# A change to a kernel

A Trainium2 kernel in Tile. Each change is traced through the code before it is run; then its result is given, and at the end why.

## The inputs

From the reference program:

~~~python
D_MODEL = 1024
BATCH = 1
SEQ = 256
DEPTH = 1
MEM_LEN = 256
POOL_WIDTH = D_MODEL // 2
POOL_WINDOWS = (2, 4, 8, 16)
POOL_GROUP = POOL_WIDTH // len(POOL_WINDOWS)
ATTN_WIDTH = D_MODEL - POOL_WIDTH
ATTN_HEAD_DIM = 64
ATTN_HEADS = ATTN_WIDTH // ATTN_HEAD_DIM
IN_WIDTH = POOL_WIDTH + 3 * ATTN_WIDTH
MOBA_BLOCK = 256
MOBA_TOPK = 3
Q_CHUNK = 16
XATTN_HEADS = 4
XATTN_HEAD_DIM = D_MODEL // XATTN_HEADS
D_FF = -(-8 * D_MODEL // (3 * 256)) * 256
DEEPNORM_ALPHA = (2.0 * DEPTH) ** 0.25
DEEPNORM_BETA = (8.0 * DEPTH) ** -0.25
LN_EPS = 1e-5
kernel_name = "hymba_pool_moba_deepnorm_layer"
_drawn_inputs = setup_inputs
def setup_inputs(seed: int = 0) -> dict:
    key = jax.random.key(seed)
    ks = jax.random.split(key, 20)
    f32 = jnp.float32
    nrm = lambda k, shape, s: jax.random.normal(k, shape, f32) * s
    L, D = DEPTH, D_MODEL
    return {
        "x": nrm(ks[0], (BATCH, SEQ, D), 1.0),
        "mem": nrm(ks[1], (BATCH, MEM_LEN, D), 1.0),
        "w_in": nrm(ks[2], (L, D, IN_WIDTH), D ** -0.5),
        "w_pool": nrm(ks[3], (L, len(POOL_WINDOWS), POOL_GROUP, POOL_GROUP), POOL_GROUP ** -0.5),
        "pool_scale": 1.0 + nrm(ks[4], (L, POOL_WIDTH), 0.02),
        "w_out": nrm(ks[5], (L, D, D), D ** -0.5 * DEEPNORM_BETA),
        "ln1_g": 1.0 + nrm(ks[6], (L, D), 0.02),
        "ln1_b": nrm(ks[7], (L, D), 0.02),
        "w_xq": nrm(ks[8], (L, D, D), D ** -0.5),
        "w_xkv": nrm(ks[9], (L, D, 2 * D), D ** -0.5),
        "w_xo": nrm(ks[10], (L, D, D), D ** -0.5 * DEEPNORM_BETA),
        "ln2_g": 1.0 + nrm(ks[11], (L, D), 0.02),
        "ln2_b": nrm(ks[12], (L, D), 0.02),
        "w_gate": nrm(ks[13], (L, D, D_FF), D ** -0.5),
        "w_up": nrm(ks[14], (L, D, D_FF), D ** -0.5),
        "w_down": nrm(ks[15], (L, D_FF, D), D_FF ** -0.5 * DEEPNORM_BETA),
        "ln3_g": 1.0 + nrm(ks[16], (L, D), 0.02),
        "ln3_b": nrm(ks[17], (L, D), 0.02),
    }
def setup_inputs(seed=0):
    import zlib
    import numpy as np
    out = dict(_drawn_inputs(seed))
    spreads = {}
    factors = {'pool_scale': 8.0,
     'ln1_b': 2.761,
     'ln2_g': 2.728,
     'ln2_b': 2.769,
     'ln3_g': 2.861,
     'ln3_b': 2.874}
    for name, (base, spread) in spreads.items():
        noise = np.random.default_rng([zlib.crc32(name.encode()), seed]).standard_normal(out[name].shape)
        drawn = base * np.exp(spread * noise) if base else spread * noise
        out[name] = __import__('jax').numpy.asarray(drawn.astype(out[name].dtype))
    for name, factor in factors.items():
        out[name] = (out[name] * factor).astype(out[name].dtype)
    return out
~~~

## The kernel

This version passes the check below.

~~~python
from contextlib import ExitStack
import concourse.bass as bass
import concourse.tile as tile
from concourse import mybir
from concourse.masks import make_identity
from concourse._compat import with_exitstack
F32 = mybir.dt.float32
F32R = mybir.dt.float32r
AF = mybir.ActivationFunctionType
OP = mybir.AluOpType
AX = mybir.AxisListType
P = 128
D = 1024
S = 256
T = S // P
KD = D // P
CW = 256
HD = 64
XH = 4
DFF = 2816
FB = DFF // P
NFC = DFF // CW
WINDOWS = (2, 4, 8, 16)
PADW = 16
ALPHA = 2.0 ** 0.25
EPS = 1e-5
NEG = -3.0e38
RAW_BUFS, W_BUFS, LATE_BUFS = 7, 8, 2
A8_BUFS = 11
PR_BUFS = 6
BUSY = 7
DOWN = (1, 2, 0, 3, 4, 5, 6, 7, 8, 9, 10)
SEVEN = (1, 2, 3, 4, 5, 6, 7)
LAST = DOWN[-3:]
ALL = slice(None)
CUT = 640
def r32(t):
    return t.bitcast(F32)
class Stream:
    def __init__(self, nc, raw_pool, pool):
        self.nc, self.raw_pool, self.pool = nc, raw_pool, pool
        self.pairs, self.corner = {}, {}
        self.src, self.raws, self.tiles, self.homes = [], [], [], []
        self.loads, self.splits = {}, {}
        self.used, self.held = 0, True
        self.pace, self.asked = 1, 0
        self.cuts, self.casts = {}, {}
        self.late, self.ahead = None, W_BUFS
    def add(self, src, parts=2):
        n = src.shape[1] // parts
        first = len(self.src)
        self.src += [src[:, i * n:(i + 1) * n, :] for i in range(parts)]
        return range(first, len(self.src))
    def add_pair(self, upper, lower):
        first = len(self.src)
        self.src += [upper, lower, None]
        for i in range(3):
            self.pairs[first + i] = (first, i)
        return range(first, first + 3)
    def before(self, number, load):
        self.loads.setdefault(number, []).append(load)
    def before_split(self, number, split):
        self.splits.setdefault(number, []).append(split)
    def fetch(self, upto, queue):
        while len(self.raws) < min(upto, len(self.src)):
            i = len(self.raws)
            for load in self.loads.pop(i, []):
                load()
            src = self.src[i]
            sums = i in self.pairs and self.pairs[i][1] == 2
            if i < len(self.homes):
                raw = self.homes[i]
            else:
                raw = self.raw_pool.tile(self.shape(i), F32, tag="raw", name=f"w{i}r")
            if src is not None:
                for s, q in self.cuts.get(i, [(slice(None), queue)]):
                    q.dma_start(raw[:, :, s], src[:, :, s])
            elif sums:
                upper, lower = self.src[i - 2:i]
                h = upper.shape[2] // 2
                self.nc.sync.dma_start(raw[:, :, :h], upper[:, :, h:])
                self.nc.sync.dma_start(raw[:, :, h:], lower[:, :, h:])
                self.nc.gpsimd.dma_start(raw, upper, accum_op=OP.add)
            self.raws.append(raw)
    def shape(self, i):
        return list((self.src[i - 1] if self.src[i] is None else self.src[i]).shape)
    def widen(self, pool):
        self.late, self.ahead = (len(self.tiles), pool), W_BUFS + LATE_BUFS
    def fetch_ahead(self):
        while len(self.raws) < len(self.src):
            i, done = len(self.raws), len(self.tiles)
            waiting = [j for j in range(len(self.homes), i)
                       if (self.pairs[j][0] + 2 if j in self.pairs else j) >= done]
            if len(waiting) >= RAW_BUFS:
                break
            self.fetch(i + 1, self.nc.sync)
    def prepare_pair(self, i, hi, lo):
        nc = self.nc
        first, step = self.pairs[i]
        self.fetch(first + 3, nc.sync)
        x, y, z = self.raws[first:first + 3]
        h = x.shape[2] // 2
        (x1, x2), (y1, y2), (z1, z2) = [(a[:, :, :h], a[:, :, h:]) for a in (x, y, z)]
        sub = nc.vector.tensor_sub
        if step == 0:
            own = self.corner[first] = self.own(first)
            nc.scalar.copy(own[:, 0:1, :], x1)
            nc.scalar.copy(hi, y)
            sub(own[:, 1:2, :], x1, r32(own[:, 0:1, :]))
            nc.vector.tensor_add(x2, y2, z1)
            sub(lo, y, r32(hi))
        elif step == 1:
            nc.scalar.copy(hi, z)
            nc.vector.tensor_add(x1, y1, x2)
            sub(lo, z, r32(hi))
        else:
            nc.scalar.copy(hi, x)
            sub(lo, x, r32(hi))
    def prepare(self, upto, eng=None):
        nc = self.nc
        while len(self.tiles) < min(upto, len(self.src)):
            i = len(self.tiles)
            src = self.src[i]
            for split in self.splits.pop(i, []):
                split()
            self.fetch(i + 1, nc.sync)
            raw = self.raws[i]
            shape = self.shape(i)
            pool = self.pool
            if self.late and (i - self.late[0]) % self.ahead < LATE_BUFS:
                pool = self.late[1]
            hi = pool.tile(shape, F32R, tag="hi", name=f"w{i}h")
            lo = pool.tile(shape, F32R, tag="lo", name=f"w{i}l")
            if i in self.pairs:
                self.prepare_pair(i, hi, lo)
                self.tiles.append((hi, lo))
                self.fetch_ahead()
                continue
            for group in self.casts.get(i, [[slice(None)]]):
                for s in group:
                    nc.scalar.copy(hi[:, :, s], raw[:, :, s])
                s = slice(group[0].start, group[-1].stop)
                (eng or nc.vector).tensor_sub(lo[:, :, s], raw[:, :, s], r32(hi[:, :, s]))
            self.tiles.append((hi, lo))
            self.fetch_ahead()
    def next(self):
        if not self.held:
            self.prepare(min(self.used + self.ahead, len(self.tiles) + 1))
    def get(self, numbers, k):
        n = self.src[numbers[0]].shape[1]
        self.prepare(numbers[k // n] + 1)
        self.asked += 1
        if not self.held and self.asked % self.pace == 0:
            self.prepare(min(self.used + self.ahead, len(self.tiles) + 1))
        return self.parts_of(numbers, k)
    def parts_of(self, numbers, k):
        n = self.src[numbers[0]].shape[1]
        hi, lo = self.tiles[numbers[k // n]]
        return hi[:, k % n, :], lo[:, k % n, :]
    def rows(self, numbers):
        return sum(self.src[i].shape[1] for i in numbers)
    def done(self, numbers, k):
        n = self.src[numbers[0]].shape[1]
        if k % n == n - 1:
            self.used += 1
@with_exitstack
def decoder_layer(
    ctx: ExitStack, tc: tile.TileContext, x, x_t, mem_t, w_qkv, w_u, w_pool, w_out,
    ln1_g, ln1_b, w_xq, w_xk, w_xkv, w_xo, ln2_g, ln2_b, w_gu, w_down, ln3_g, ln3_b, out,
):
    nc = tc.nc
    cp = ctx.enter_context(tc.tile_pool(name="const", bufs=1))
    rp = ctx.enter_context(tc.tile_pool(name="raw", bufs=RAW_BUFS, side="right"))
    wp = ctx.enter_context(tc.tile_pool(name="weights", bufs=W_BUFS))
    ap = ctx.enter_context(tc.tile_pool(name="acts", bufs=A8_BUFS))
    sp = ctx.enter_context(tc.tile_pool(name="small", bufs=3))
    pa = ctx.enter_context(tc.tile_pool(name="pacc", bufs=4, space=bass.MemoryType.PSUM))
    pb = ctx.enter_context(tc.tile_pool(name="pmisc", bufs=4, space=bass.MemoryType.PSUM))
    ctx.enter_context(tc.manual_schedule())
    early = ctx.enter_context(ExitStack())
    ep = early.enter_context(tc.tile_pool(name="early", bufs=1))
    def a8(name, dt=F32):
        return ap.tile([P, KD, S], dt, tag="a8", name=name)
    def bank(name):
        return pb.tile([P, 512], F32, tag="b", name=name)
    def accbank(name):
        return pa.tile([P, 512], F32, tag="acc", name=name)
    ws = Stream(nc, rp, wp)
    def cols(w, c):
        return ws.add(w[c])
    def rows(w, k0, c0, nk=1, width=D):
        return ws.add(w[k0 * P:(k0 + nk) * P, c0:c0 + width].rearrange("(k p) n -> p k n", p=P), 1)
    def block(w, at, shape):
        j, n = shape
        return w[at:at + P * j * n].rearrange("(p j n) -> p j n", p=P, j=j)
    c_qk = []
    for k in range(KD):
        if k < 3:
            first = [ws.add(block(w_qkv, (2 * k + j) * P * 512, (1, 512)), 1)[0] for j in range(2)]
            c_qk.append(range(first[0], first[1] + 1))
        else:
            c_qk.append(ws.add(block(w_qkv, k * P * 1024, (2, 512)), 1))
    c_v = [ws.add(block(w_qkv, (KD + i) * P * 1024, (2, 512)), 1) for i in range(KD // 2)]
    ws.cuts[0] = [(slice(0, 256), nc.scalar), (slice(256, 512), nc.scalar)]
    ws.casts[0] = [[slice(0, 128), slice(128, 256)], [slice(256, 512)]]
    c_u = [cols(w_u, c) for c in range(2)]
    c_xk = [cols(w_xk, c) for c in range(4)]
    c_mix = [rows(w_out, k, 0) for k in range(KD)]
    c_xv = [rows(w_xkv, k, D) for k in range(KD)]
    c_xq = [cols(w_xq, c) for c in range(4)]
    c_xo = [rows(w_xo, k, 0) for k in range(KD)]
    c_gu = [ws.add(w_gu[c], 4) for c in range(NFC)]
    c_dn = {}
    for c in DOWN:
        tiles = [w_down[k * P:(k + 1) * P, :].rearrange("(k p) n -> p k n", p=P) for k in (2 * c, 2 * c + 1)]
        c_dn[c] = ws.add_pair(*tiles) if c in SEVEN else [ws.add(w, 1)[0] for w in tiles]
    ws.own = lambda i: sp.tile([P, 2, 512], F32R, tag="pair", bufs=3, name=f"w{i}c")
    xt = ap.tile([P, T, D], F32, tag="a8", name="xt")
    class Both:
        def __init__(self, name):
            self.tiles = [ap.tile([P, KD // 2, 2, S], F32R, tag="a8", name=f"{name}{i}") for i in range(2)]
        def parts(self, k, n, ts=ALL):
            t, j = self.tiles[k // 4], k % 4
            return t[:, j:j + n, 0, ts], t[:, j:j + n, 1, ts]
        def pair(self, k, ts=ALL):
            t, j = self.tiles[k // 4], k % 4
            return t[:, j, 0, ts], t[:, j, 1, ts]
        def both(self, k):
            return self.tiles[k // 4][:, k % 4].rearrange("p a s -> p (a s)")
    xT, mT = Both("xT"), Both("mT")
    def load_x():
        nc.sync.dma_start(xt, x.rearrange("(t p) d -> p t d", p=P))
    xr = a8("xr")
    home = [ap.tile([P, 4, 512], F32, tag="a8", name=f"wr{i}") for i in range(2)]
    ws.homes = [home[0][:, n:n + 1, :] for n in range(4)]
    ws.homes += [home[1][:, 0:1, :], home[1][:, 1:2, :], home[1][:, 2:4, :]]
    def load_xt(k, n=2):
        nc.sync.dma_start(xr[:, k:k + n, :], block(x_t, k * P * S, (n, S)))
    def split_xt(k, n=2):
        split(*xT.parts(k, n), xr[:, k:k + n, :])
    mr = []
    def load_mem():
        mr.append(a8("mr"))
        nc.sync.dma_start(mr[0], mem_t)
    def split_mem(k):
        split(*mT.parts(k, 4), mr[0][:, k:k + 4, :])
    pool_w = ep.tile([P, 4 * P + 4], F32, name="pool_w")
    psc = pool_w[:, 4 * P:]
    def load_pool():
        nc.sync.dma_start(pool_w, w_pool)
    gb, gbs = {}, {}
    def load_norm(tag, i, v):
        def load():
            if i not in gbs:
                gbs[i] = ap.tile([P, 2, D], F32, tag="a8", name=f"gb{i}")
            gb[tag, i] = gbs[i][:, "gb".index(tag), :]
            nc.sync.dma_start(gb[tag, i], v[None, :].to_broadcast([P, D]))
        return load
    ws.before(c_v[3][0], load_mem)
    ws.before(c_xk[1][0], load_pool)
    ws.before(c_mix[0][0], load_x)
    ws.before(c_xq[2][0], load_norm("g", 2, ln2_g))
    ws.before(c_xo[0][0], load_norm("b", 2, ln2_b))
    ws.before(c_dn[LAST[0]][0], load_norm("g", 3, ln3_g))
    ws.before(c_dn[LAST[0]][1], load_norm("b", 3, ln3_b))
    ident = cp.tile([P, P], F32, name="ident")
    make_identity(nc, ident)
    ident_r = cp.tile([P, P], F32R, name="ident_r")
    nc.vector.tensor_copy(ident_r, ident)
    tri = ep.tile([P, S], F32, name="tri")
    nc.gpsimd.memset(tri, 0.0)
    nc.gpsimd.affine_select(
        out=tri[:, P:], in_=tri[:, P:], compare_op=OP.is_ge, fill=NEG, base=0,
        pattern=[[-1, P]], channel_multiplier=1,
    )
    cnt = ep.tile([P, PADW], F32, name="cnt")
    nc.gpsimd.iota(cnt, pattern=[[1, PADW]], base=1, channel_multiplier=0,
                   allow_small_or_imprecise_dtypes=True)
    mhalf = cp.tile([P, 32], F32, name="mhalf")[:, 0:1]
    nc.vector.memset(mhalf, -0.5)
    upad = ep.tile([P, 4, PADW + S], F32, name="upad")
    nc.vector.memset(upad[:, :, :PADW], 0.0)
    fac = ep.tile([P, 4, PADW], F32, name="fac")
    def three(ps, w, y, start, stop, part=False):
        (wa, wb), (ya, yb) = w, y
        nc.tensor.matmul(ps, wa, ya, start=start, stop=False, skip_group_check=part)
        nc.tensor.matmul(ps, wa, yb, start=False, stop=False, skip_group_check=part)
        nc.tensor.matmul(ps, wb, ya, start=False, stop=stop, skip_group_check=part)
    def pair(hl, *ix):
        return hl[0][ix], hl[1][ix]
    def proj_both(pss, numbers, yT, group=KD):
        for k0 in range(0, KD, group):
            for k in range(k0, k0 + group):
                hi, _ = ws.get(numbers, k)
                for b, ps in enumerate(pss):
                    nc.tensor.matmul(ps, hi[:, b * P:(b + 1) * P], yT.both(k), start=k == 0, stop=False,
                                     skip_group_check=True)
                yield
            for k in range(k0, k0 + group):
                _, lo = ws.parts_of(numbers, k)
                for b, ps in enumerate(pss):
                    nc.tensor.matmul(ps[:, S:], lo[:, b * P:(b + 1) * P], yT.pair(k)[0], start=False,
                                     stop=k == KD - 1, skip_group_check=True)
                ws.done(numbers, k)
                if ws.pace == 1:
                    ws.next()
                yield
    def proj_n(pss, numbers, yT, last=True):
        for k in range(KD):
            for t, ps in pss.items():
                three(ps, yT.pair(k, slice(t * P, (t + 1) * P)), ws.get(numbers, k), k == 0, k == KD - 1)
            if last:
                ws.done(numbers, k)
            yield
    def proj_rows(acc, chunks, get, pieces, first, last, free, again=False):
        last_k = sum(ws.rows(numbers) for numbers in chunks) - 1
        k0 = 0
        for numbers in chunks:
            nk = ws.rows(numbers)
            for t in sorted({piece[0] for piece in pieces}):
                for j in range(nk):
                    k = k0 + j
                    y = pair(get(k), ALL, slice(t * P, (t + 1) * P))
                    hi, lo = ws.get(numbers, j)
                    for piece in pieces:
                        if piece[0] == t:
                            s = slice(*piece[1:])
                            three(acc[piece], y, (hi[:, s], lo[:, s]), first and k == 0, last and k == last_k,
                                  again)
                    if free and t == pieces[-1][0]:
                        ws.done(numbers, j)
                    yield
            k0 += nk
    def run(gen, n=None):
        while n is None or n > 0:
            if next(gen, gen) is gen:
                return False
            n = None if n is None else n - 1
        return True
    def split(h, l, ps):
        nc.scalar.copy(h, ps)
        nc.vector.tensor_sub(l, ps, r32(h))
    def split_scaled(h, l, ps, scale):
        nc.scalar.mul(h, ps, scale)
        nc.vector.scalar_tensor_tensor(l, ps, scale, r32(h), op0=OP.mult, op1=OP.subtract)
    def transpose_tok(dst, tok, t, k0):
        ps = bank("tp")
        for k in range(4):
            nc.tensor.transpose(ps[:, k * P:(k + 1) * P], tok[:, (k0 + k) * P:(k0 + k + 1) * P], ident)
        ts = slice(t * P, (t + 1) * P)
        split(*dst.parts(k0, 4, ts), ps.rearrange("p (k t) -> p k t", k=4))
    qkT = a8("qkT")
    qT, kT = qkT[:, 0:4, :], qkT[:, 4:8, :]
    def keep_busy(n):
        ps = bank("busy")
        spark = nc.const_aps.tensor(0.0, [P, P], F32)
        for _ in range(n):
            nc.tensor.matmul(ps[:, :P], spark, spark, start=True, stop=True)
    qk = [accbank(f"pqk{i}").rearrange("p (f t) -> p f t", f=2) for i in range(4)]
    def keep_qk(i):
        dst = qkT[:, 2 * i:2 * i + 2, :]
        if i == 0:
            nc.scalar.mul(dst, qk[i], HD ** -0.5)
        elif i == 1:
            nc.vector.tensor_scalar(dst, qk[i], HD ** -0.5, None, op0=OP.mult)
        elif i == 2:
            nc.scalar.copy(dst, qk[i])
        else:
            nc.vector.tensor_copy(dst, qk[i])
    def product_qk(k):
        x_hi, x_lo = xT.pair(k)
        for j in range(2):
            hi, lo = ws.get(c_qk[k], j)
            halves = (2 * j, 2 * j + 1)
            order = [(i, f, hi, y) for i in halves for f in range(2) for y in (x_hi, x_lo)]
            order += [(i, f, lo, x_hi) for i in halves for f in range(2)]
            if k == j == 0:
                order = [(i, f, w, y) for i in halves for w, y in ((hi, x_hi), (hi, x_lo), (lo, x_hi))
                         for f in range(2)]
            for i, f, w, y in order:
                c = 2 * (i % 2) + f
                nc.tensor.matmul(qk[i][:, f, :], w[:, c * P:(c + 1) * P], y,
                                 start=k == 0 and f == 0 and w is hi and y is x_hi,
                                 stop=k == KD - 1 and w is lo, skip_group_check=True)
                if k == KD - 1 and w is lo and f == 1:
                    keep_qk(i)
            ws.done(c_qk[k], j)
    keep_busy(BUSY)
    for k in range(2, KD, 2):
        ws.before_split(c_qk[k][0], lambda k=k: split_xt(k))
    load_xt(0, 1)
    ws.fetch(2, nc.sync)
    load_xt(1, 1)
    ws.fetch(4, nc.sync)
    load_xt(2)
    ws.fetch(7, nc.sync)
    load_xt(4)
    ws.fetch(9, nc.sync)
    load_xt(6)
    for g, w in enumerate(WINDOWS):
        nc.vector.tensor_scalar(fac[:, g, :], cnt, float(w), 1.0 / w, op0=OP.min, op1=OP.mult)
    nc.vector.reciprocal(fac, fac)
    x0_hi, x0_lo = xT.pair(0)
    nc.vector.tensor_copy(x0_hi, xr[:, 0, :])
    nc.vector.tensor_sub(x0_lo, xr[:, 0, :], r32(x0_hi))
    ws.prepare(2)
    split_xt(1, 1)
    ws.held = False
    for k in range(KD):
        ws.held = k >= 6
        product_qk(k)
    ws.held = False
    def exps(dst, src, mx, sign=1.0):
        sm = sp.tile([P, 2], F32, name="sm", bufs=6)
        for j in range(2):
            nc.scalar.activation(dst[:, j, :], src[:, j, :], AF.Exp, bias=mx[:, j:j + 1], scale=sign,
                                 accum_out=sm[:, j:j + 1])
        return sm
    def scaled(dst, sm):
        nc.vector.reciprocal(sm, sm)
        for j in range(2):
            nc.vector.tensor_scalar(dst[:, j, :], dst[:, j, :], sm[:, j:j + 1], None, op0=OP.mult)
    def negmax(src):
        mx = sp.tile([P, 2], F32, name="mx", bufs=6)
        nc.vector.tensor_reduce(mx, src, op=OP.max, axis=AX.X, negate=True)
        return mx
    probs = {}
    def scores(hq, t):
        w = (t + 1) * P
        pss = [bank(f"ps{j}").rearrange("p (h s) -> p h s", h=2) for j in range(2)]
        for h in range(2):
            for j in range(2):
                hs = slice(j * HD, (j + 1) * HD)
                hp = 2 * hq + h
                nc.tensor.matmul(pss[j][:, h, :w], qT[hs, hp, t * P:(t + 1) * P], kT[hs, hp, :w],
                                 start=True, stop=True)
        todo = []
        for j in range(2):
            pr = sp.tile([P, 2, S], F32, name="pr", bufs=PR_BUFS)[:, :, :w]
            mx = sp.tile([P, 2], F32, name="mx", bufs=6)
            for h in range(2):
                nc.vector.tensor_tensor_reduce(pr[:, h, :], pss[j][:, h, :w], tri[:, S - w:], -1.0, -NEG,
                                               op0=OP.add, op1=OP.min, accum_out=mx[:, h:h + 1])
            todo.append((pr, exps(pr, pr, mx, -1.0)))
            probs[hq, t, j] = pr
        for pr, sm in todo:
            scaled(pr, sm)
    cT = (a8("cTh", F32R), a8("cTl", F32R))
    pts = {}
    def probs_t(hp):
        p0 = bank("pt0").rearrange("p (j t) -> p j t", j=2)
        p1 = bank("pt1")[:, :S].rearrange("p (j t) -> p j t", j=2)
        for j in range(2):
            q0, q1 = probs[hp // 2, 0, j][:, hp % 2], probs[hp // 2, 1, j][:, hp % 2]
            nc.tensor.transpose(p0[:, j, :P], q0[:, :P], ident)
            nc.tensor.transpose(p0[:, j, P:], q1[:, :P], ident)
            nc.tensor.transpose(p1[:, j, :], q1[:, P:], ident)
        sb = sp.tile([P, 2, 512], F32, name="sb", tag="pair", bufs=3)
        s0, s1 = sb[:, :, :S], sb[:, :, S:S + P]
        nc.vector.tensor_copy(s0, p0)
        nc.scalar.copy(s1, p1)
        pts[hp] = s0, s1
    vt = sp.tile([P, T, 512], F32, name="vt", tag="pair", bufs=3)
    def attend(hp):
        s0, s1 = pts[hp]
        po = bank("po")
        for j in range(2):
            hs = slice(j * HD, (j + 1) * HD)
            vs = slice((2 * hp + j) * HD, (2 * hp + j + 1) * HD)
            nc.tensor.matmul(po[hs, :S], vt[:, 0, vs], s0[:, j, :], start=True, stop=False)
            nc.tensor.matmul(po[hs, P:S], vt[:, 1, vs], s1[:, j, :], start=False, stop=True)
        split(cT[0][:, 4 + hp, :], cT[1][:, 4 + hp, :], po[:, :S])
    sums = {}
    def windows(c):
        cur, n = upad[:, 2 * c:2 * c + 2, :], 1
        for j, g in enumerate((2 * c, 2 * c + 1)):
            while n < WINDOWS[g]:
                nxt = ep.tile([P, 2, PADW + S], F32, name="win", bufs=4)
                nc.gpsimd.tensor_add(nxt[:, j:, 2 * n - 1:], cur[:, j:, 2 * n - 1:], cur[:, j:, n - 1:PADW + S - n])
                cur, n = nxt, 2 * n
            sums[g] = cur[:, j, :]
            nc.gpsimd.tensor_mul(sums[g][:, PADW:2 * PADW], sums[g][:, PADW:2 * PADW], fac[:, g, :])
    def pool_diff(g):
        pl = upad[:, g, PADW:]
        nc.vector.scalar_tensor_tensor(pl, sums[g][:, PADW:], 1.0 / WINDOWS[g], pl, op0=OP.mult, op1=OP.subtract)
    def mix_pool(g):
        pm = bank("pm")
        nc.tensor.matmul(pm[:, :S], pool_w[:, g * P:(g + 1) * P], upad[:, g, PADW:], start=True, stop=True)
        nc.scalar.activation(cT[0][:, g, :], pm[:, :S], AF.Copy, bias=0.0, scale=psc[:, g:g + 1])
        nc.vector.scalar_tensor_tensor(cT[1][:, g, :], pm[:, :S], psc[:, g:g + 1],
                                       r32(cT[0][:, g, :]), op0=OP.mult, op1=OP.subtract)
    def do_v():
        pieces = [(t, 0, 512) for t in range(T)]
        acc = {piece: accbank("pv") for piece in pieces}
        yield from proj_rows(acc, c_v, xT.pair, pieces, True, True, True)
        for piece in pieces:
            nc.scalar.copy(vt[:, piece[0], :], acc[piece])
    def do_u():
        for c in range(2):
            pss = [accbank("pu") for _ in range(2)]
            yield from proj_both(pss, c_u[c], xT, 4)
            for f, ps in enumerate(pss):
                y = upad[:, 2 * c + f, PADW:]
                nc.scalar.copy(y, ps[:, S:])
                nc.vector.tensor_add(y, ps[:, :S], y)
            windows(c)
    xkT = (a8("xkTh", F32R), a8("xkTl", F32R))
    def split_both(hi, lo, left, pss):
        for f, ps in enumerate(pss):
            nc.scalar.copy(hi[:, f], ps[:, :S])
        for f, ps in enumerate(pss):
            nc.vector.tensor_sub(left[:, f], ps[:, :S], r32(hi[:, f]))
        for f, ps in enumerate(pss):
            nc.vector.tensor_add(lo[:, f], ps[:, S:], left[:, f])
    def do_xk():
        for c in range(4):
            pss = [accbank("pxk") for _ in range(2)]
            yield from proj_both(pss, c_xk[c], mT, 4)
            left = sp.tile([P, 2, S], F32, name="xkl", tag="pr", bufs=PR_BUFS)
            split_both(*[y[:, 2 * c:2 * c + 2, :] for y in xkT], left, pss)
    v, u, xk = do_v(), do_u(), do_xk()
    ws.pace = 3
    run(v, 2)
    scores(0, 0)
    run(v, 4)
    scores(0, 1)
    run(v)
    run(u, 4)
    probs_t(0)
    run(u, 6)
    scores(1, 0)
    probs_t(1)
    run(u, 6)
    attend(0)
    split_mem(0)
    run(u, 6)
    scores(1, 1)
    attend(1)
    split_mem(4)
    pool_diff(0)
    pool_diff(1)
    run(u)
    run(xk, 7)
    ws.held = True
    run(xk, 5)
    probs_t(2)
    mix_pool(0)
    ws.held = False
    run(xk, 8)
    probs_t(3)
    mix_pool(1)
    pool_diff(2)
    run(xk, 8)
    attend(2)
    mix_pool(2)
    pool_diff(3)
    ws.pace = 2
    run(xk, 8)
    attend(3)
    mix_pool(3)
    run(xk)
    ws.pace = 1
    early.close()
    late = ctx.enter_context(tc.tile_pool(name="late", bufs=LATE_BUFS))
    rows_of = {}
    class Norm:
        def __init__(self, i, t, tok, dst=None):
            self.i, self.tok = i, tok
            if t == 0:
                rows_of[i] = ap.tile([P, T, D], F32, tag="a8", name=f"r{i}")
            self.r = rows_of[i][:, t, :]
            self.dst = self.r if dst is None else dst
            self.st = sp.tile([P, 4, 6], F32, name="st")
            self.n = 0
        def add(self, c0, c1, acc):
            self.sum(c0, c1, acc)
            self.measure(c0, c1)
        def sum(self, c0, c1, acc):
            s = slice(c0, c1)
            nc.vector.scalar_tensor_tensor(self.r[:, s], self.tok[:, s], ALPHA, acc, op0=OP.mult, op1=OP.add)
        def measure(self, c0, c1, src=None):
            nc.vector.bn_stats(self.st[:, self.n, :], self.r[:, c0:c1] if src is None else src)
            self.n += 1
        def stats(self):
            self.mv = sp.tile([P, 2], F32, name="mv")
            nc.vector.bn_aggr(self.mv, self.st[:, :self.n, :])
            self.rs = sp.tile([P, 1], F32, name="rs")
            nc.vector.tensor_scalar(self.rs, self.mv[:, 1:2], EPS, None, op0=OP.add)
            nc.gpsimd.tensor_tensor(self.rs, self.rs, mhalf, op=OP.pow)
        def centre(self, c0, c1, src=None):
            s = slice(c0, c1)
            r = self.r[:, s]
            nc.vector.scalar_tensor_tensor(r, r if src is None else src, self.mv[:, 0:1], gb["g", self.i][:, s],
                                           op0=OP.subtract, op1=OP.mult)
        def scale(self, c0, c1):
            s = slice(c0, c1)
            nc.vector.scalar_tensor_tensor(self.dst[:, s], self.r[:, s], self.rs, gb["b", self.i][:, s],
                                           op0=OP.mult, op1=OP.add)
        def scale_apart(self, c0, c1):
            s = slice(c0, c1)
            nc.scalar.activation(self.dst[:, s], self.r[:, s], AF.Copy, bias=0.0, scale=self.rs)
            nc.gpsimd.tensor_add(self.dst[:, s], self.dst[:, s], gb["b", self.i][:, s])
        def finish(self):
            self.stats()
            for half in HALVES:
                self.centre(*half)
            for half in HALVES:
                self.scale(*half)
    HALVES = ((0, 512), (512, D))
    PIECES = tuple((t, *half) for t in range(T) for half in HALVES)
    def project(chunks, get, held, pieces=PIECES):
        acc = {piece: accbank("acc") for piece in PIECES}
        if pieces != PIECES:
            (*_, (_, _, c), _), last = pieces, PIECES[-1]
            acc[pieces[-2]], acc[pieces[-1]] = acc[last][:, :c - last[1]], bank("acc")[:, :last[2] - c]
        head, rest = chunks[:-held], chunks[-held:]
        done = sum(ws.rows(numbers) for numbers in head)
        if head:
            yield from proj_rows(acc, head, get, PIECES, True, pieces != PIECES, True)
        ws.prepare(ws.used + ws.ahead)
        ws.prepare(ws.used + ws.ahead, nc.gpsimd)
        ws.held = True
        for piece in pieces:
            yield from proj_rows(acc, rest, lambda k: get(done + k), [piece], not head or piece[1] % 512 != 0, True,
                                 piece == pieces[-1], bool(head) and pieces != PIECES)
            yield piece, acc[last] if pieces != PIECES and piece == pieces[-2] else acc[piece]
    def until(gen):
        for got in gen:
            if got is not None:
                return got
    load_norm("g", 1, ln1_g)()
    load_norm("b", 1, ln1_b)()
    h1 = ap.tile([P, T, D], F32, tag="a8", name="h1")
    mix = project(c_mix, lambda k: (cT[0][:, k], cT[1][:, k]), 4)
    for t in range(T):
        norm = Norm(1, t, xt[:, t, :], h1[:, t, :])
        for half in HALVES:
            norm.add(*half, until(mix)[1])
        norm.finish()
    run(mix)
    ws.held = False
    h1T = Both("h1T")
    xv = [ap.tile([P, T, D], F32R, tag="a8", name=f"xv{i}") for i in range(2)]
    def do_xv():
        acc = {piece: accbank("xv") for piece in PIECES}
        yield from proj_rows(acc, c_xv, mT.pair,
                             PIECES, True, True, True)
        for t, c0, c1 in PIECES:
            split(xv[0][:, t, c0:c1], xv[1][:, t, c0:c1], acc[t, c0, c1])
    gv = do_xv()
    run(gv, 8)
    for t in range(T):
        for k0 in (0, 4):
            transpose_tok(h1T, h1[:, t, :], t, k0)
            run(gv, 2)
    run(gv)
    oT = (a8("oTh", F32R), a8("oTl", F32R))
    xqT, xpr, xpt = {}, {}, {}
    def do_xq(h):
        pss = [(bank if h == 0 else accbank)("pxq") for _ in range(2)]
        yield from proj_both(pss, c_xq[h], h1T)
        xqT[h] = hi, lo = [sp.tile([P, 2, S], F32R, name=f"xq{i}", tag="pr", bufs=PR_BUFS) for i in range(2)]
        left = sp.tile([P, 2, S], F32, name="xql", tag="pr", bufs=PR_BUFS)
        for f, ps in enumerate(pss):
            nc.scalar.mul(hi[:, f], ps[:, :S], 256 ** -0.5)
            nc.vector.scalar_tensor_tensor(left[:, f], ps[:, :S], 256 ** -0.5, r32(hi[:, f]),
                                           op0=OP.mult, op1=OP.subtract)
            nc.vector.scalar_tensor_tensor(lo[:, f], ps[:, S:], 256 ** -0.5, left[:, f],
                                           op0=OP.mult, op1=OP.add)
    def xscores(h):
        ps = bank("xs").rearrange("p (t s) -> p t s", t=2)
        q_hi, q_lo = xqT[h]
        order = [(t, kk, q_hi, k) for t in range(T) for kk in range(2) for k in xkT]
        order += [(t, kk, q_lo, xkT[0]) for t in range(T) for kk in range(2)]
        for n, (t, kk, q, k) in enumerate(order):
            nc.tensor.matmul(ps[:, t, :], q[:, kk, t * P:(t + 1) * P], k[:, 2 * h + kk], start=n == 0,
                             stop=q is q_lo and kk == 1, skip_group_check=True)
        pr = sp.tile([P, 2, S], F32, name="xpr", tag="pr", bufs=PR_BUFS)
        scaled(pr, exps(pr, ps, negmax(ps)))
        xpr[h] = pr
    def xprobs_t(h):
        pp = bank("xpt").rearrange("p (s t) -> p s t", s=2)
        for s in range(2):
            for t in range(T):
                nc.tensor.transpose(pp[:, s, t * P:(t + 1) * P], xpr[h][:, t, s * P:(s + 1) * P], ident)
        st = sp.tile([P, 2, 2, S], F32R, name="xst", tag="pair", bufs=3)
        xpt[h] = st[:, 0], st[:, 1]
        split(*xpt[h], pp)
    def xattend(h):
        po = bank("xo").rearrange("p (d t) -> p d t", d=2)
        for dd in range(2):
            for s in range(2):
                c = h * 256 + dd * P
                three(po[:, dd, :], pair(xv, ALL, s, slice(c, c + P)), pair(xpt[h], ALL, s), s == 0, s == 1)
        split(oT[0][:, 2 * h:2 * h + 2, :], oT[1][:, 2 * h:2 * h + 2, :], po)
    xq = [do_xq(h) for h in range(XH)]
    run(xq[0])
    run(xq[1], 7)
    xscores(0)
    run(xq[1])
    run(xq[2], 3)
    xprobs_t(0)
    run(xq[2], 4)
    xscores(1)
    run(xq[2])
    run(xq[3], 3)
    xprobs_t(1)
    run(xq[3], 4)
    xscores(2)
    xattend(0)
    run(xq[3])
    h2T = Both("h2T")
    h2 = ap.tile([P, T, D], F32, tag="a8", name="h2")
    xo = project(c_xo, lambda k: (oT[0][:, k], oT[1][:, k]), 4)
    xattend(1)
    run(xo, 1)
    xprobs_t(2)
    run(xo, 2)
    xscores(3)
    xattend(2)
    run(xo, 3)
    xprobs_t(3)
    run(xo, 2)
    xattend(3)
    norm = Norm(2, 0, h1[:, 0, :], h2[:, 0, :])
    for half in HALVES:
        norm.add(*half, until(xo)[1])
    norm.finish()
    norm = Norm(2, 1, h1[:, 1, :], h2[:, 1, :])
    acc0 = until(xo)[1]
    warm = sp.tile([P, 40], F32, name="warm", bufs=1)[:, 0:1]
    nc.scalar.activation(warm, mhalf, AF.Silu, bias=0.0, scale=1.0)
    run(xo, 3)
    norm.add(*HALVES[0], acc0)
    transpose_tok(h2T, h2[:, 0, :], 0, 0)
    norm.add(*HALVES[1], until(xo)[1])
    norm.stats()
    transpose_tok(h2T, h2[:, 0, :], 0, 4)
    for half in HALVES:
        norm.centre(*half)
        norm.scale(*half)
    run(xo)
    gT, shared = {}, {}
    def gated_parts(c):
        if c in SEVEN:
            t = ap.tile([P, 2, 8, P], F32R, tag="a8", name=f"g{c}")
            gT[c] = t[:, 0], t[:, 1]
            return
        i, j = divmod([c for c in sorted(DOWN) if c not in SEVEN].index(c), 2)
        if i == 0 and j == 0:
            shared[i] = ap.tile([P, 2, 8, P], F32R, tag="a8", name=f"go{i}")
        if i == 0:
            gT[c] = tuple(shared[i][:, n, 4 * j:4 * j + 4] for n in range(2))
        elif j == 0:
            gT[c] = tuple(sp.tile([P, 4, P], F32R, name=f"go{n}", tag="pr", bufs=PR_BUFS) for n in range(2))
        else:
            t = ap.tile([P, 2, 4, P], F32R, tag="a8", name=f"go{i}")
            gT[c] = t[:, 0], t[:, 1]
    def gated_pair(c, k, t):
        return pair(gT[c], ALL, 2 * k + t)
    sg0 = sp.tile([P, T, CW], F32, name="sg", tag="pr", bufs=PR_BUFS)
    def gated_row(t, ps):
        sg = sg0[:, t, :]
        nc.scalar.activation(sg, ps[:, :CW], AF.Silu, bias=0.0, scale=1.0)
        nc.vector.tensor_mul(sg, sg, ps[:, CW:])
    def gated_t():
        pt = bank("pgt").rearrange("p (f t) -> p f t", f=2)
        for t in range(T):
            for f in range(2):
                nc.tensor.transpose(pt[:, f, t * P:(t + 1) * P], sg0[:, t, f * P:(f + 1) * P], ident)
        gated_parts(0)
        split(gT[0][0], gT[0][1], pt.rearrange("p f (t s) -> p (f t) s", t=T))
    class Gated:
        def __init__(self, c, pss):
            self.c, self.pss = c, pss
            self.sums = [sp.tile([P, 2, S], F32, name="sg", tag="pr", bufs=PR_BUFS) for _ in range(2)]
        def add(self):
            for i, y in enumerate(self.sums):
                for f in range(2):
                    ps = self.pss[2 * i + f]
                    nc.scalar.copy(y[:, f, :], ps[:, S:])
                    nc.vector.tensor_add(y[:, f, :], ps[:, :S], y[:, f, :])
        def multiply(self):
            gate, up = self.sums
            nc.scalar.activation(gate, gate, AF.Silu, bias=0.0, scale=1.0)
            nc.vector.tensor_mul(gate, gate, up)
        def split(self):
            gated_parts(self.c)
            hi, lo = gT[self.c]
            q = self.sums[0].rearrange("p f (t s) -> p (f t) s", t=T)
            split(hi[:, 0:4], lo[:, 0:4], q)
            if self.c in SEVEN:
                a11, a21, a12, a22 = [q[:, i] for i in range(4)]
                sums = sp.tile([P, 4, P], F32, name="sg", tag="pr", bufs=PR_BUFS)
                s1, s2, s3, s4 = [sums[:, i] for i in range(4)]
                nc.vector.tensor_sub(s1, a21, a22)
                nc.vector.tensor_sub(s3, a11, a21)
                nc.vector.tensor_sub(s2, s1, a11)
                nc.vector.tensor_add(s4, a12, s2)
                split(hi[:, 4:8], lo[:, 4:8], sums)
    first = [bank("pg") for t in range(T)]
    gu0 = proj_n({0: first[0]}, c_gu[0], h2T, False)
    run(gu0, 7)
    transpose_tok(h2T, h2[:, 1, :], 1, 0)
    run(gu0)
    gated_row(0, first[0])
    transpose_tok(h2T, h2[:, 1, :], 1, 4)
    ws.held = False
    run(proj_n({1: first[1]}, c_gu[0], h2T))
    gated_row(1, first[1])
    left = None
    for c in range(1, NFC):
        pss = [(accbank if c % 2 else bank)("pg") for _ in range(4)]
        if c == 3:
            ws.widen(late)
        gu = proj_both(pss, c_gu[c], h2T, KD if c < NFC - 3 else 2)
        run(gu, 2)
        if left:
            left.multiply()
        run(gu, 2)
        if left:
            left.split()
        else:
            run(gu, 4)
            gated_t()
        if c == NFC - 1:
            run(gu, 2 * KD - 5)
            ws.held = True
        run(gu)
        left = Gated(c, pss)
        left.add()
    ws.held = False
    ws.next()
    def store(t, y, c0, c1, queue=nc.sync):
        queue.dma_start(out[t * P:(t + 1) * P, c0:c1], y[:, c0:c1])
    m = {n: accbank(f"m{n}") for n in (1, 2, 3, 5)}
    m |= {n: bank(f"m{n}") for n in (7, 6, 4, 0)}
    begun = set()
    def into(n, y, w, cols=ALL, ps=None):
        three((m[n] if ps is None else ps)[:, cols], y, w, n not in begun, True, True)
        begun.add(n)
    def seven(c):
        first = c_dn[c][0]
        plan = (((1, 0, None), (2, 2, 0), (3, 7, 1)), ((5, 4, 0), (7, 6, 1)), ((6, 5, 1), (4, 3, 0)))
        for i, products in enumerate(plan):
            ws.prepare(first + i + 1)
            hi, lo = ws.tiles[first + i]
            for n, form, half in products:
                if half is None:
                    own = ws.corner[first]
                    w = own[:, 0], own[:, 1]
                else:
                    w = tuple(a[:, 0, half * 512:(half + 1) * 512] for a in (hi, lo))
                into(n, pair(gT[c], ALL, form), w)
                yield
            ws.used += 1
            ws.next()
    QUARTERS = {2: (0, 0, 512), 3: (0, 512, D), 4: (1, 0, 512), 0: (1, 512, D)}
    def eight(c):
        for k, number in enumerate(c_dn[c]):
            ws.prepare(number + 1)
            hi, lo = ws.tiles[number]
            for n, (t, c0, c1) in QUARTERS.items():
                into(n, gated_pair(c, k, t), (hi[:, 0, c0:c1], lo[:, 0, c0:c1]))
            ws.used += 1
            ws.next()
            yield
    def pieces():
        for group in (((2, 0, 512), (3, 0, 512)), ((4, 0, 512),), ((0, 0, 256),), ((0, 256, 512),)):
            n, c0, c1 = group[0]
            ps = accbank("acc")[:, :c1 - c0] if c0 else None
            for part in rest if c0 else ():
                nc.tensor.matmul(ps, ident_r, part, start=part is rest[0], stop=False, skip_group_check=True)
            for c in LAST:
                for k, number in enumerate(c_dn[c]):
                    ws.prepare(number + 1)
                    for n, c0, c1 in group:
                        t, first, _ = QUARTERS[n]
                        w = pair(ws.tiles[number], ALL, 0, slice(first + c0, first + c1))
                        if ps is None:
                            into(n, gated_pair(c, k, t), w, slice(c0, c1))
                        else:
                            three(ps, gated_pair(c, k, t), w, False, True, True)
                    yield
            for n, *_ in group:
                yield m[n] if ps is None else ps
    def down():
        for c in DOWN[:-len(LAST)]:
            yield from (seven if c in SEVEN else eight)(c)
    dn = down()
    run(dn, 2)
    left.multiply()
    run(dn, 1)
    left.split()
    run(dn)
    lower, upper = slice(0, 512), slice(512, D)
    norms = [Norm(3, t, h2[:, t, :]) for t in range(T)]
    def with_residual(t, s, y):
        nc.vector.scalar_tensor_tensor(norms[t].r[:, s], h2[:, t, s], ALPHA, y, op0=OP.mult, op1=OP.add)
    def add(norm, c0, c1, acc):
        nc.vector.tensor_add(norm.r[:, c0:c1], acc, norm.r[:, c0:c1])
    def shared_sum(name):
        return sp.tile([P, 512], F32, name=name, tag="pr", bufs=PR_BUFS)
    m1, u2, u3 = [shared_sum(name) for name in ("m1", "u2", "u3")]
    nc.scalar.copy(m1, m[1])
    with_residual(0, lower, m[1])
    nc.vector.tensor_add(u2, m[6], m1)
    with_residual(0, upper, m[5])
    nc.vector.tensor_add(u3, m[7], u2)
    with_residual(1, upper, m[5])
    nc.vector.tensor_sub(norms[0].r[:, upper], norms[0].r[:, upper], u2)
    nc.vector.tensor_sub(norms[1].r[:, upper], norms[1].r[:, upper], u3)
    with_residual(1, lower, u3)
    add(norms[1], 768, D, m[0][:, 256:])
    rest = [sp.tile([P, CW], F32R, name=f"rest{i}", tag="pr", bufs=PR_BUFS) for i in range(2)]
    nc.scalar.copy(rest[0], norms[1].r[:, 768:])
    dn = pieces()
    norm = norms[0]
    for half in HALVES:
        add(norm, *half, until(dn))
    for half in HALVES:
        norm.measure(*half)
    nc.vector.tensor_sub(rest[1], norms[1].r[:, 768:], r32(rest[0]))
    norm.stats()
    for half in HALVES:
        norm.centre(*half)
    for half in HALVES:
        norm.scale_apart(*half)
    store(0, norm.r, 0, D)
    norm = norms[1]
    add(norm, *HALVES[0], until(dn))
    norm.measure(*HALVES[0])
    add(norm, 512, 768, until(dn)[:, :256])
    norm.measure(512, 768)
    acc = until(dn)
    norm.measure(768, D, acc)
    norm.stats()
    norm.centre(768, D, acc)
    norm.centre(CUT, 768)
    norm.centre(0, CUT)
    diag = sp.tile([P, P], F32, name="diag", tag="pr", bufs=PR_BUFS)
    nc.scalar.activation(diag, ident, AF.Copy, bias=0.0, scale=norm.rs)
    ps = bank("end")[:, :D - CUT]
    nc.tensor.matmul(ps, ident, gb["b", 3][:, CUT:], start=True, stop=False)
    nc.tensor.matmul(ps, diag, norm.r[:, CUT:], start=False, stop=True)
    norm.scale(0, 512)
    store(1, norm.r, 0, 512)
    nc.scalar.copy(norm.r[:, CUT:], ps)
    store(1, norm.r, CUT, D, nc.scalar)
    norm.scale(512, CUT)
    store(1, norm.r, 512, CUT)
    run(dn)
_INS = ["x", "x_t", "mem_t", "w_qkv", "w_u", "w_pool", "w_out", "ln1_g", "ln1_b", "w_xq", "w_xk",
        "w_xkv", "w_xo", "ln2_g", "ln2_b", "w_gu", "w_down", "ln3_g", "ln3_b"]
def kernel(**inputs):
    import numpy as np
    import concourse.bacc as bacc
    from concourse.bass_utils import run_bass_kernel_spmd
    nc = bacc.Bacc("TRN2", target_bir_lowering=False, num_devices=1, dynamic_dma_scratch_size=512)
    arrays, args = {}, []
    given = {name: np.asarray(a).reshape(np.shape(a)[1:]) for name, a in inputs.items()}
    def transposed(a):
        return a.reshape(S, KD, P).transpose(2, 1, 0)
    def chunks(w):
        return w.reshape(KD, P, -1, CW).transpose(2, 1, 0, 3)
    given["w_pool"] = np.concatenate([given["w_pool"].transpose(1, 0, 2).reshape(P, 4 * P),
                                      given["pool_scale"].reshape(4, P).T], axis=1)
    def blocks(a, groups):
        a = a.reshape(-1, P, a.shape[1])
        return np.concatenate([a[g].transpose(1, 0, 2).ravel() for g in groups])
    w_in, pairs = given["w_in"], [[k, k + 1] for k in range(0, KD, 2)]
    given["x_t"] = blocks(given["x"].T, [[0], [1]] + pairs[1:])
    given["mem_t"] = transposed(given["mem"])
    first = w_in[:3 * P, 512:1536].reshape(3, P, 2, 512).transpose(0, 2, 1, 3)
    given["w_qkv"] = np.concatenate([first.ravel(), w_in[3 * P:, 512:1536].ravel(), blocks(w_in[:, 1536:], pairs)])
    given["w_u"], given["w_xk"] = chunks(given["w_in"][:, :512]), chunks(given["w_xkv"][:, :D])
    given["w_xq"] = chunks(given["w_xq"])
    given["w_gu"] = np.concatenate([chunks(given["w_gate"]), chunks(given["w_up"])], axis=3)
    for name in _INS:
        a = np.ascontiguousarray(given[name])
        arrays[f"in_{name}"] = a
        args.append(nc.dram_tensor(f"in_{name}", a.shape, mybir.dt.from_np(a.dtype), kind="ExternalInput").ap())
    args.append(nc.dram_tensor("out_0", (S, D), F32, kind="ExternalOutput").ap())
    with tile.TileContext(nc) as tc:
        decoder_layer(tc, *args)
    r = run_bass_kernel_spmd(nc, [arrays], core_ids=[0])
    return r.results[0]["out_0"].reshape(1, S, D)
~~~

## The check

Each version is built for the chip and then run in the instruction-level simulator with its race detector on. The run must end, and the outputs must be finite and agree with the reference within bounds. A version can fail by a data race, a semaphore race, a deadlock, NaN or inf, wrong values, a read of memory that it has not written, or a refusal by the build. The simulator fills memory that was never written with NaN and refuses most reads of bytes that still belong to an earlier tile. Tile gives a tile its slot at its first write; tiles of one tag take their slots in the order in which the code first writes them, while other ready work may be reordered; a deadlock over slots is found when the kernel is built.

## Change 1, to the kernel above

~~~diff
--- before.py
+++ after.py
@@ -29,8 +29,8 @@
 A8_BUFS = 11
 PR_BUFS = 6
 BUSY = 7
-DOWN = (1, 2, 0, 3, 4, 5, 6, 7, 8, 9, 10)
-SEVEN = (1, 2, 3, 4, 5, 6, 7)
+DOWN = (1, 2, 3, 4, 5, 6, 7, 8, 0, 9, 10)
+SEVEN = (1, 2, 3, 4, 5, 6, 7, 8)
 LAST = DOWN[-3:]
 ALL = slice(None)
 CUT = 640
~~~

### Trace

1. Hunk by hunk.
   - `DOWN` becomes (1,2,3,4,5,6,7,8,0,9,10). Chunk 0 moves from third place to ninth, and chunk 8 comes before it.
   - `SEVEN` gains 8, so `c_dn[8]` becomes a pair (three stream numbers) and `gT[8]` takes a `g8` tile of tag "a8".
   - `LAST = DOWN[-3:]` is unedited but now evaluates to (0,9,10) instead of (8,9,10). This touches the norm-3 load hooks, `gated_parts`, `down()`, `pieces()` and the PSUM banks `m[...]`.

2. Stream numbers and hooks. `c_dn[c] = ws.add_pair(*tiles) if c in SEVEN else [...]` gives chunks 1 to 8 three numbers each and chunks 0, 9, 10 two each. `ws.before(c_dn[LAST[0]][1], ...)` indexes `c_dn[0]`, a list of two, so both hooks exist. The weights are appended in `DOWN` order, which is also the order of use.

3. Does `gated_parts` still place the non-seven chunks? The sorted rest was [0,8,9,10] and is now [0,9,10].
   - Chunk 0 has (i,j)=(0,0) and creates `shared[0]`. `gated_t` runs during c=1, so it is first.
   - Chunk 9 has (0,1) and takes columns 4 to 7 of `shared[0]`, which exists by then.
   - Chunk 10 has (1,0) and takes two "pr" tiles `go0`, `go1`.
   - The "a8" count in this phase was g1..g7, go0 and go1, nine tiles. It is now g1..g8 and go0, also nine.

4. "pr" pressure, PR_BUFS = 6. `go0`/`go1` are now written by `left.split()` for chunk 10, after the chunk 9 `sums` are done, and live until `pieces()` ends. Then come m1, u2, u3 and two `rest` tiles: 2+3+2 = 7 first writes over six slots. `m1` has its last reader at `tensor_add(u2, m[6], m1)`, before `rest[1]` is written, so a slot comes free.

5. Does `down()` still cover the chunks before `pieces()`? `for c in DOWN[:-len(LAST)]` was 1,2,0,3,...,7 and is now 1,...,8. On the third trip `eight(0)` used to run; now every trip is `seven`, and `eight` is never called. The six weight tiles of 0, 9, 10 are left for `pieces()`, the same number as those of 8, 9, 10 earlier, so the weight slots are not strained.

6. Which banks does `seven` write? Its plan names n = 1, 2, 3; then 5, 7; then 6, 4. Running c=1, a middle c=4 and c=8 gives the same set {1,2,3,4,5,6,7}. Bank 0 is absent. It appears in `QUARTERS = {..., 0: (1, 512, D)}`, which is reached from `eight` and from `pieces`. In the earlier version `eight(0)` issued `into(0, ...)` over 512 columns with start=True. Now no instruction up to the end of `run(dn)` writes `m[0]`.

7. Who reads `m[0]` next? Straight after `with_residual(1, lower, u3)` stands `add(norms[1], 768, D, m[0][:, 256:])`, a VectorE `tensor_add` whose PSUM operand is columns 256 to 511 of that bank. It precedes `dn = pieces()`. Could a matmul from `pieces()` supply those bytes first? The generator has not started, and its first two groups use banks 2, 3 and 4. Its third group is `((0, 0, 256),)`, writing only columns 0 to 255. The fourth, `((0, 256, 512),)`, has c0 = 256, so it goes to a fresh `accbank("acc")` slice. Thus `m[0][:, 256:]` is written nowhere in the program.

8. What do those bytes hold? `m |= {n: bank(...) for n in (7, 6, 4, 0)}` makes a new tile of tag "b" in a four-slot pool, previously used by gate/up sums and transposes. A tile takes its slot at its first write, and this one has none before the read. The operand is therefore unwritten memory or an earlier tile's bytes. No finite, intended value is available on any schedule.

9. Remaining places. Banks 2, 3 and 4 are begun by `seven`, so `into` in `pieces()` accumulates correctly on them. The `rest` matmuls would add the polluted `norms[1].r[:, 768:]`, a consequence of step 7. The `pair` tag gains one more tile over its three slots, with reads finished within each `seven` trip.

10. Weighing. The unwritten read of `m[0][:, 256:]` is certain and comes before any effect on the output. A build refusal or a NaN is a possible alternative appearance of this same fault. The forecast is failure by a read of memory never written.

Verdict before the run: it reads memory that it has not written, or goes out of bounds (chance of passing: 3 in 100).

### Result

The version read memory that it had not written, or went out of bounds.

~~~text
RuntimeError: Attempt to read data for psum tensor m0_3317 (id: 134) accessed memory that's potentially conflicting with
  - pg_3198 (line 185, id: 126)
~~~

## Trying a fix

Steps 6 to 8 found it: `m0_3317` (id 134) is `m[0]`, read by `add(norms[1], 768, D, m[0][:, 256:])`; `pg_3198` (line 185, id 126) is the earlier tile there. With no `eight` chunk before `pieces()`, that partial sum is empty, so its addition should go.

~~~diff
--- before.py
+++ after.py
@@ -912,5 +912,4 @@
     nc.vector.tensor_sub(norms[1].r[:, upper], norms[1].r[:, upper], u3)
     with_residual(1, lower, u3)
-    add(norms[1], 768, D, m[0][:, 256:])
     rest = [sp.tile([P, CW], F32R, name=f"rest{i}", tag="pr", bufs=PR_BUFS) for i in range(2)]
     nc.scalar.copy(rest[0], norms[1].r[:, 768:])
~~~

Chunks 0, 9 and 10 reach columns 768 to 1023 through the fresh bank with `rest`, so nothing is lost. Columns 0 to 255 of `m[0]` begin in `pieces()` with start=True, since 0 is not in `begun`. `g8` makes twelve "a8" tiles over eleven slots until `h2T` ends, but the failing run got past that point. Left over is the rounding of one more `seven` chunk and a fault hidden in the tail; passing is likely. Chance of passing: 88 in 100.

The patched version passed the check.

The run confirms the cure, though the patched version was not run on a chip: nothing reads columns 256 to 511 of `m[0]` any more, and the change stays whole. It gives up only an empty term. `g8` waiting for a slot held by `h2T` did no harm. The check passes on its bounds; it does not measure how much rounding the eighth seven-product chunk adds. `eight` remains defined but uncalled.

## Why change 1 failed

The deciding rule is the check's own: most reads of bytes that still belong to an earlier tile are refused, whatever they hold, and this VectorE `tensor_add` is such a read. Before the change, `eight(0)`, third in `DOWN`, had written the whole bank ahead of the add. With chunks 1 to 8 in the seven-product form, `m[5]` and the subtraction of `u3` carry that quarter without it.

A chip run of the failing version (not made) would likely give wrong values: the Trainium skill's PSUM page says that nothing resets PSUM data within a process and that VectorE can read old bytes left in a bank, so stale sums would enter columns 768 to 1023 of output rows 128 to 255 and, through the norm's statistics, the rest of those rows.

The trace in hindsight. The forecast before the first run was right, and steps 6 and 7 decided it. The run settled the doubt left in steps 8 and 10 between unwritten memory, an earlier tile's bytes, a build refusal and NaN: it was an earlier tile's bytes. Step 3's count of nine gated "a8" tiles holds, but leaves out `h2` and the two tiles of `h2T`, which make twelve over eleven slots when `g8` comes; the runs show that this wait resolves. Step 4 is right that `m1` is free before `rest[1]`, but its count of seven "pr" first writes leaves out `diag`, an eighth; `u2` has had its last read before `diag` is written. Step 1 names `gated_parts` among what the new value of `LAST` touches, but that function reads only `SEVEN` and `DOWN`. The polluted `rest` values of step 9 went away with the add.

To carry over. When an edit to a work list empties one branch of a dispatch, list the accumulator banks that this branch wrote, and check each later read of them, by column range, for a remaining writer that is issued first.
